# A change to a kernel

A Trainium2 kernel in raw Bass. Each change is traced through the code before it is run; then its result is given, and at the end why.

## The inputs

From the reference program:

~~~python
D_MODEL = 1024
BATCH = 1
SEQ = 512
DEPTH = 2
DEC_BATCH = 8
DEC_SEQ = 8
PAST_LEN = 2048
PAGE_SIZE = 128
N_EVEN = (DEPTH + 1) // 2
N_ODD = DEPTH // 2
RMS_EPS = 1e-6
D_A = D_MODEL // 2
POOL_WINDOWS = (2, 4, 8, 16)
POOL_GROUP = D_A // len(POOL_WINDOWS)
POOL_HIST = max(POOL_WINDOWS) - 1
H_B = 4
HD_B = 64
D_B = H_B * 2 * HD_B
Q_BLOCK = 128
D_C = D_MODEL // 2
CONV_W = 3
D_WINDOWS = ((128, 1), (512, 4), (2048, 16))
H_DG = 8
HD_D = 64
D_DG = H_DG * HD_D
D_FF = 4 * D_MODEL
D_IN_AB = D_A + 3 * D_B
D_IN_CD = 3 * D_C + 3 * len(D_WINDOWS) * D_DG
D_MIX_AB = D_A + D_B
D_MIX_CD = D_C + D_DG
kernel_name = "hybrid_pool_diffattn_shortconv_dilated_step"
_drawn_inputs = setup_inputs
def setup_inputs(seed: int = 0) -> dict:
    key = jax.random.key(seed)
    ks = jax.random.split(key, 24)
    f32 = jnp.float32
    n_pages = PAST_LEN // PAGE_SIZE
    n_pool = (DEC_BATCH * n_pages * 5) // 4
    def nrm(k, shape, scale=1.0):
        return jax.random.normal(k, shape, f32) * scale
    page_table = jax.random.permutation(ks[0], n_pool)[:DEC_BATCH * n_pages].reshape(DEC_BATCH, n_pages).astype(jnp.int32)
    d_bufs = [nrm(ks[1 + g], (N_ODD, DEC_BATCH, min(w, PAST_LEN), 2, H_DG, HD_D)) for g, (w, _) in enumerate(D_WINDOWS)]
    return {
        'x_prompt': nrm(ks[4], (BATCH, SEQ, D_MODEL)),
        'x_sample': nrm(ks[5], (DEC_BATCH, DEC_SEQ, D_MODEL)),
        'state_a_pool': nrm(ks[6], (N_EVEN, DEC_BATCH, POOL_HIST, D_A)),
        'cache_b_kv': nrm(ks[7], (N_EVEN, n_pool, PAGE_SIZE, 2, H_B, 2 * HD_B)),
        'state_c_conv': nrm(ks[8], (N_ODD, DEC_BATCH, CONV_W - 1, D_C)),
        'cache_d0_kv': d_bufs[0],
        'cache_d1_kv': d_bufs[1],
        'cache_d2_kv': d_bufs[2],
        'page_table': page_table,
        'norm_mix_g': 1.0 + nrm(ks[9], (DEPTH, D_MODEL), 0.05),
        'norm_mlp_g': 1.0 + nrm(ks[10], (DEPTH, D_MODEL), 0.05),
        'norm_out_g': 1.0 + nrm(ks[11], (D_MODEL,), 0.05),
        'w_in_ab': nrm(ks[12], (N_EVEN, D_MODEL, D_IN_AB), D_MODEL ** -0.5),
        'w_out_ab': nrm(ks[13], (N_EVEN, D_MIX_AB, D_MODEL), D_MIX_AB ** -0.5),
        'a_mix': nrm(ks[14], (N_EVEN, len(POOL_WINDOWS), POOL_GROUP, POOL_GROUP), POOL_GROUP ** -0.5),
        'a_scale': 1.0 + nrm(ks[15], (N_EVEN, D_A), 0.1),
        'b_lam': nrm(ks[16], (N_EVEN, 4, HD_B), 0.1),
        'b_subln_g': 1.0 + nrm(ks[17], (N_EVEN, 2 * HD_B), 0.05),
        'w_in_cd': nrm(ks[18], (N_ODD, D_MODEL, D_IN_CD), D_MODEL ** -0.5),
        'w_out_cd': nrm(ks[19], (N_ODD, D_MIX_CD, D_MODEL), D_MIX_CD ** -0.5),
        'c_conv_w': nrm(ks[20], (N_ODD, CONV_W, D_C), CONV_W ** -0.5),
        'w_up': nrm(ks[21], (DEPTH, D_MODEL, D_FF), D_MODEL ** -0.5),
        'w_down': nrm(ks[22], (DEPTH, D_FF, D_MODEL), D_FF ** -0.5),
    }
def setup_inputs(seed=0):
    import zlib
    import numpy as np
    out = dict(_drawn_inputs(seed))
    spreads = {}
    factors = {}
    for name, (base, spread) in spreads.items():
        noise = np.random.default_rng([zlib.crc32(name.encode()), seed]).standard_normal(out[name].shape)
        drawn = base * np.exp(spread * noise) if base else spread * noise
        out[name] = __import__('jax').numpy.asarray(drawn.astype(out[name].dtype))
    for name, factor in factors.items():
        out[name] = (out[name] * factor).astype(out[name].dtype)
    return out
~~~

## The kernel

This version passes the check below. Parts that the changes do not touch are left out, as marked.

~~~python
from contextlib import ExitStack, contextmanager
import numpy as np
import concourse.bass as bass
from concourse import mybir
F32 = mybir.dt.float32
F32R = mybir.dt.float32r
I32 = mybir.dt.int32
ALU = mybir.AluOpType
ACT = mybir.ActivationFunctionType
AX = mybir.AxisListType
ds = bass.ds
P = 128
D = 1024
KT_N = D // P
SEQ, NB, TS = 512, 8, 8
NS = NB * TS
N = SEQ + NS
NH = N // 2
# ... lines 19 to 23 left out
WIN, DIL = (128, 512, 2048), (1, 4, 16)
FF = 4 * D
T_AB, T_OA, T_M0 = 0, 16, 24
ROUNDS, MLP_T = 14, 68
T_CD = T_M0 + MLP_T
# ... lines 29 to 111 left out
def build(nc, a):
    with ExitStack() as ctx:
        sem = lambda name: ctx.enter_context(nc.semaphore(name))
        pp = [ctx.enter_context(nc.psum_tensor(f"pp{i}", [P, 1024], F32)) for i in range(4)]
        bank = [pp[i // 2][:, 512 * (i % 2):512 * (i % 2) + 512] for i in range(8)]
        halves = [pp[i][:, :].rearrange("p (h c) -> p h c", h=2)[:, :, 0:NH] for i in range(4)]
        acc = pp[0:2]
        acc_h = halves[0:2]
# ... lines 120 to 123 left out
        def at(name, word, words, dt=F32):
            assert word + words <= total, (name, word + words, total)
            return nc.alloc_sbuf_tensor_at(name, [P, words], dt, offset=base + 4 * word)
        def tiles(t, n, first=0):
            return t[:, first * N:(first + n) * N].rearrange("p (k n) -> p k n", n=N)
        W_X, W_A, W_B = 0, KT_N * N, 3 * KT_N * N
        W_RAW = W_B + 2 * KT_N * N
        W_W = W_RAW + 4096
        W_PROJ = W_W + 4096
        W_TMP = W_PROJ + 16 * N
        W_CONST = W_TMP + 6 * N
        W_G = W_CONST + NC_
        W_S = W_G + 64
# ... lines 137 to 140 left out
        ahk, alk, bhk, blk = (tiles(t, 8) for t in (a_hi, a_lo, b_hi, b_lo))
# ... lines 142 to 145 left out
        whi_v = [t[:, :].rearrange("p (k n) -> p k n", k=KT_N) for t in whi]
        wlo_v = [t[:, :].rearrange("p (k n) -> p k n", k=KT_N) for t in wlo]
        proj = at("proj", W_PROJ, 16 * N)
        pk = tiles(proj, 16)
        rnorm = at("rnorm", W_TMP, N)
        r_h = rnorm[:, :].rearrange("p (h c) -> p h c", h=2)
# ... lines 152 to 159 left out
        ident, ones = cc("ident"), cc("ones")
        G_MIX, G_MLP, G_OUT, G_SCALE, G_CONV, G_SUBLN, G_HEAD = 0, 16, 32, 40, 44, 56, 57
        W_V, W_K, W_Q, W_E = W_S, W_S + 2048, W_S + 3072, W_S + 6144
        W_QST = W_S + 7168
        W_STAT = W_TMP + 3 * N
# ... lines 165 to 169 left out
        kv_v = [t[:, :].rearrange("p (g v f) -> p g v f", g=4, v=2) for t in kvring]
# ... lines 171 to 173 left out
        q_s = qkv_s[:, :, 0:256].rearrange("p g (i n) -> p g i n", i=4)
        k_s = qkv_s[:, :, 256:512].rearrange("p g (i n) -> p g i n", i=4)
        v_s = qkv_s[:, :, 512:1024]
        e2 = [at(f"e{i}", W_E + 512 * i, 512) for i in range(2)]
        q_st = at("q_st", W_QST, 384)[:, :].rearrange("p (g i c) -> p g i c", g=3, i=4)
        neglam = at("neglam", W_QST + 384, 2)
        pages = nc.alloc_sbuf_tensor_at("pages", [1, P], I32, offset=base + 4 * (W_Q + 2928))
        lam_in = at("lam_in", W_E, 256)
        lam_t = at("lam_t", W_E + 256, 132)
        pt_l0 = [at(f"pt_l0{i}", W_K + 512 * i, 512) for i in range(2)]
# ... lines 184 to 195 left out
        orun0 = at("orun0", W_TMP + N, 1024)
        pool_a = at("pool_a", W_Q + 1024, 2 * 528)[:, :].rearrange("p (i c) -> p i c", i=2)
        pool_s = at("pool_s", W_Q + 1024 + 1056, 2 * 184)[:, :].rearrange("p (i b c) -> p i b c", i=2, b=NB)
        hist_f = at("hist_f", W_Q + 1024 + 1056 + 368, 480)[:, :].rearrange("p (g b c) -> p g b c", g=4, b=NB)
# ... lines 200 to 205 stand in the diff
        kt1 = at("kt1", W_B + 6144, 2048)[:, :].rearrange("p (i g n) -> p i g n", i=4, g=4)
        prod2 = [at(f"prod2{u}", W_B + 6144 + 512 * u, 512) for u in range(2)]
        qtok2 = at("qtok2", W_B + 7168, 512, F32R)
        qdup2 = at("qdup2", W_B + 6144 + 512, 512)
        qhi2, both2 = at("qhi2", W_B + 6144, 512, F32R), at("both2", W_B + 7808, NS, F32R)
        st2 = at("st2", W_B + 7680, P)
# ... lines 212 to 254 left out
        S_NEG, S_TMP, S_ALPHA, S_SUM, S_RUN, S_REC, S_COMB = 0, 9, 10, 19, 28, 32, 40
        samp0 = at("samp0", W_STAT, 512)
# ... lines 257 to 265 left out
        whi_ready, wlo_ready = sem("whi_ready"), sem("wlo_ready")
        tile_done, acc_free = sem("tile_done"), sem("acc_free")
        ahi_ready, a_ready = sem("ahi_ready"), sem("a_ready")
# ... lines 269 to 275 left out
        dve_step, pool_step = sem("dve_step"), sem("pool_step")
# ... lines 277 to 282 left out
        gains_q, qs_saved = sem("gains_or_q_ready"), sem("qs_saved")
        hist_ps, hist_done, rows_ps, rows_done, rows_out = (sem(n) for n in
            ("hist_ps", "hist_done", "rows_ps", "rows_done", "rows_out"))
# ... lines 286 to 292 left out
        S0 = {n: sem(f"sa0_{n}") for n in
              ("kv00", "kv01", "kv10", "kv11", "kv20", "kv21", "kv30", "kv31", "q", "kt_ps", "kt_a", "kt_d", "s", "neg", "e",
               "pt_ps", "pt", "o_ps", "o", "fin", "fin_ps", "fin_d")}
# ... lines 296 to 316 left out
        GO = (2, 1, 0)
# ... lines 318 to 327 left out
        NP, NB0 = NB // 2, 9
# ... lines 329 to 345 left out
        def each_pair(engine, body):
            body(0)
# ... lines 348 to 361 stand in the diff
                engine.wait_ge(semaphore, value)
        def keys_beside(j, i, keys, pages):
            if i < NB0 - 2:
# ... lines 365 to 381 stand in the diff
            src = a[f"cache_d{g}_kv"][0][b].rearrange("(i s) v h e -> i s v (h e)", s=DIL[g])[:, s_, kv, :]
            if kv == 0:
                if NK <= j < NK + 64:
                    eng.wait_ge(s1_kt_d, 1 + j - NK + 1)
                elif j >= NK:
                    eng.wait_ge(s1_kt_ps, 1 + j - NK + 1)
# ... lines 388 to 415 left out
        def _(sp):
            def unit(w, col, n, slot, wait=True):
                if wait:
                    sp.wait_ge(wlo_ready, 2 * n - 2)
                sp.dma_start(raw_v[slot].rearrange("p k j n -> p k (j n)"),
                             w.rearrange("(k p) n -> p k n", p=P)[:, :, ds(col, 256)]).then_inc(raw_loaded[slot], 16)
            def matrix(w, t0, n_tiles, first=0):
                if n_tiles // 4 - first == 1:
                    for s in range(2):
                        unit(w, 512 * first + 256 * s, t0 // 2 + 2 * first + s, s)
                    return
                with sp.Fori(first, n_tiles // 4) as i:
                    for s in range(2):
                        unit(w, i * 512 + 256 * s, i * 2 + t0 // 2 + s, s)
            def mlp_weights(L, t0, before_last=None):
# ... lines 431 to 449 left out
                with sp.Fori(1, 7) as i:
# ... lines 451 to 454 left out
                if before_last:
# ... lines 456 to 465 stand in the diff
                    for c in range(5):
                        n = 5 * T + c
# ... lines 468 to 470 left out
                        if c < 4:
                            src = k_buf[c][:, :] if kv == 0 else v_all[:, c, :]
                            v = out_p[0, 0].rearrange("t v h e -> t v (h e)")[:, kv, :]
                            if T == 0:
                                dst = v[P * c:P * c + P, :]
                            elif g == 0:
                                dst = v
                            elif g == 1:
                                dst = v.rearrange("(l r) f -> r l f", r=4)[c]
                            else:
                                dst = v.rearrange("(l c r) f -> c r l f", c=4, r=4)[c]
# ... lines 482 to 485 left out
                        else:
                            src = k_buf[c][0:NS, :] if kv == 0 else v_s[0:NS, g, :]
                            v = out_s[0].rearrange("b t v h e -> b t v (h e)")
                            dst = v[:, v.shape[1] - TS:, kv, :]
                        sp.dma_start(dst, src).then_inc(k_out[c] if kv == 0 else vout, 16)
            w_ab, w_oa = a["w_in_ab"][0], a["w_out_ab"][0]
# ... lines 492 to 496 left out
                             ).then_inc(s_x2[h], 16)
# ... lines 498 to 507 stand in the diff
            sp.dma_start(a_mix[:, :].rearrange("p (g d) -> p g d", g=4),
# ... lines 509 to 522 stand in the diff
            sp.wait_ge(S0["s"], NB0 * NP - 1)
            unit(w_oa, 256, T_OA // 2 + 1, 1)
            unit(w_oa, 512, T_OA // 2 + 2, 0)
            unit(w_oa, 768, T_OA // 2 + 3, 1)
# ... lines 527 to 589 left out
        def _(pe):
# ... lines 591 to 677 left out
            def token_major(T, k_tiles, v_tiles, g):
                for c in range(5):
                    for kv, (ps, done) in enumerate(((tk_ps, tk_done), (tv_ps, tv_done))):
                        bk = bank[4 + c % 2 + 2 * kv]
                        if c >= 2:
                            pe.wait_ge(done, 5 * T + c - 1)
                        rows = P if c < 4 else NS
                        for i in range(4):
                            tile = (k_tiles, v_tiles)[kv][:, i, :]
# ... lines 687 to 702 stand in the diff
                        pe.wait_ge(S["q"], j * 4 + 4)
# ... lines 704 to 745 stand in the diff
                    last = pe.matmul(out[:, 32 * b:32 * b + 32], orun[:, P * b:P * b + P], comb[:, b, :],
                                     start=True, stop=True)
                last.then_inc(fin_ps, 1)
            def transpose_x(k):
# ... lines 750 to 753 left out
                for t in range(5):
                    rows = P if t < 4 else NS
# ... lines 756 to 773 left out
            pe.transpose(bank[0][:, 0:57], gain_rows[0:57, :], ident[0:57, 0:57]).then_inc(gain_ps, 1)
            transpose_x(2)
            transpose_x(3)
            dense(lambda i: i, 1, ahk, alk, a_ready, 0, peel=True, before=opening)
            pe.wait_ge(s_hist, 32)
            for i in range(4):
# ... lines 780 to 792 stand in the diff
                h, qt = s // 4, s % 4
                if s >= 1:
                    pe.wait_ge(p_e, s)
                for m in range(2):
                    last = pe.matmul(P0_SCORES[:, 512 * m:512 * m + P * (qt + 1)],
                                     pk[64 * m:64 * m + 64, 4 + h, P * qt:P * qt + P],
# ... lines 799 to 855 left out
            def out_tile(T, ks, ready=None):
# ... lines 857 to 866 left out
                if ks[-1] == KT_N - 1:
                    last.then_inc(tile_done, 1)
            def mixed(k):
                pe.wait_ge(mix_lo, k + 1)
            def attended(k):
                pe.wait_ge(sub_l, k - 3)
                pe.wait_ge(b_ready, KT_N)
# ... lines 874 to 880 stand in the diff
# ... lines 881 to 1159 left out
        def _(dve):
# ... lines 1161 to 1164 left out
            def split_lo(G, q):
                j = q % 2
                dve.wait_ge(whi_ready, G * 4 + (q + 1))
                dve.tensor_tensor(wlo_v[j], raw_v[q // 2][:, :, j, :], whi_v[j].bitcast(F32),
                                  ALU.subtract).then_inc(wlo_ready, 1)
            def dense(group, n_groups, evac, post=None, peel=False, hook=None, static=False, last=False):
                def four(G, i):
                    for q in range(4):
                        dve.wait_ge(tile_done, G * 4 + (q + 1))
                        rooted = hook and q == 0 and isinstance(i, int) and i == 0
                        if rooted:
                            hook(G, q + 2)
                        evac(G, i, q)
                        if not (rooted or (last and q >= 2 and i == n_groups - 1)):
                            split_lo(*((G, q + 2) if q < 2 else (G + 1, q - 2)))
                        if post:
                            post(G, i, q)
                done = 0
                while done < n_groups and (static or n_groups - done == 1 or (peel and done == 0)):
                    four(group(done), done)
                    done += 1
                if done < n_groups:
                    with dve.Fori(done, n_groups) as i:
                        four(group(i), i)
# ... lines 1189 to 1196 left out
            def to_proj(group0=0):
                def evac(G, i, q):
                    dst = proj[:, ds(i * (4 * N) + (4 * group0 + q) * N, N)].rearrange("p (h c) -> p h c", h=2)
                    dve.tensor_tensor(dst, acc_h[q % 2], r_h, ALU.mult).then_inc(acc_free, 1)
                return evac
# ... lines 1202 to 1373 left out
            def token_major(T, g, parts=range(5)):
                for c in parts:
                    dve.wait_ge(tv_ps, 5 * T + c + 1)
                    if c == 0 and T:
# ... lines 1378 to 1395 stand in the diff
                        link(dve.tensor_tensor(sv, sv, mv[:, 0, ds(j * (-16) + 56, NS)], ALU.add))
                    if i == 0:
                        dve.tensor_reduce(neg(0), sb[:, 0:w], AX.X, ALU.max, negate=True).then_inc(S["neg"], 1)
                    else:
                        link(dve.tensor_reduce(tmp, sb[:, 0:w], AX.X, ALU.max, negate=True))
                        dve.wait_ge(S["neg"], j * NB0 + i)
                        dve.tensor_tensor(neg(i), tmp, neg(i - 1), ALU.min).then_inc(S["neg"], 1)
                def output(j, i):
                    al = stat[:, S_ALPHA + i:S_ALPHA + i + 1]
                    su = stat[:, S_SUM + i:S_SUM + i + 1]
                    run, o = stat[:, S_RUN + j:S_RUN + j + 1], orun[:, 2 * P * j:2 * P * j + 2 * P]
                    dve.wait_ge(S["o_ps"], j * NB0 + (i + 1))
                    at_least(dve, S["o"], j * NB0 + i)
                    if i == 0:
                        link(dve.tensor_copy(run, su))
                        dve.tensor_copy(o, OUTPUT).then_inc(S["o"], 1)
                    else:
# ... lines 1413 to 1430 stand in the diff
                    dve.tensor_copy(xk[:, k, :], pp[1 + k % 3][:, 0:N]).then_inc(x_ready, 1)
                if k == 1:
                    dve.wait_ge(gain_ps, 1)
                    dve.tensor_copy(gains[:, 0:57], bank[0][:, 0:57]).then_inc(gains_q, 1)
                    dve.wait_ge(gains_q, 1)
                    dve.tensor_scalar(dummy, ident[:, 0:1], 1.0, None, ALU.mult).then_inc(acc_free, 2)
# ... lines 1437 to 1440 left out
            def token_root():
# ... lines 1442 to 1446 left out
                dve.tensor_tensor(diag0[:, 0:SEQ].rearrange("p (t n) -> p t n", t=4),
                                  ident.unsqueeze(1).broadcast_to([P, 4, P]),
                                  r_tok0[:, 0:4].unsqueeze(2).broadcast_to([P, 4, P]), ALU.mult)
                dve.tensor_scalar(diag0[0:NS, SEQ:N], ident[0:NS, 0:NS], r_tok0[0:NS, 4:5], None,
                                  ALU.mult).then_inc(root_rows, 1)
            def row_root(G, q):
                dve.wait_ge(ms_ready, 1)
# ... lines 1454 to 1460 stand in the diff
            lt = lam_t[:, 0:128].rearrange("p (m d) -> p m d", m=2)
# ... lines 1462 to 1468 left out
            dve.tensor_scalar(gains[:, G_HEAD:G_HEAD + 1], gains[:, G_SUBLN:G_SUBLN + 1], 1.0 - LAM_INIT, None, ALU.mult)
# ... lines 1470 to 1481 stand in the diff
                nk = P * (qt + 1)
# ... lines 1483 to 1518 left out
            def combination(j0, j1):
# ... lines 1520 to 1523 left out
                dve.tensor_tensor(comb, cc("sel2").unsqueeze(1).broadcast_to([P, j1 - j0, 64]),
                                  rec.unsqueeze(2).broadcast_to([P, j1 - j0, 64]), ALU.mult).then_inc(S0["fin"], 1)
            def head_low(h):
                dve.wait_ge(sub_h, h + 1)
# ... lines 1528 to 1534 stand in the diff
            dve.wait_ge(S0["fin_ps"], 2)
# ... lines 1536 to 1538 left out
            last.then_inc(S0["fin_d"], 1)
# ... lines 1540 to 1836 left out
        def _(act):
            def split_hi(G, q, free=True):
                j = q % 2
                if j == 0:
                    late = 2 * (q < 2) * sum(G >= (t + MLP_T) // 4 for t in T_MLP) if isinstance(G, int) else 0
                    act.wait_ge(raw_loaded[q // 2], (G - late) * 16 + 16)
                act.activation(whi_v[j], raw_v[q // 2][:, :, j, :], ACT.Copy).then_inc(whi_ready, 1)
            def dense(group, n_groups, post=None, peel=False, hook=None, static=False, last=False):
                def four(G, i):
                    for q in range(4):
                        act.wait_ge(tile_done, G * 4 + (q + 1))
                        if not (last and q >= 2 and i == n_groups - 1):
                            split_hi(*((G, q + 2) if q < 2 else (G + 1, q - 2)))
                        if hook and q == 0 and isinstance(i, int) and i == 0:
                            hook()
                        if post:
                            post(G, i, q)
                done = 0
                while done < n_groups and (static or n_groups - done == 1 or (peel and done == 0)):
                    four(group(done), done)
                    done += 1
                if done < n_groups:
                    with act.Fori(done, n_groups) as i:
                        four(group(i), i)
# ... lines 1861 to 1998 left out
            def token_major(T, parts=range(5)):
                for c in parts:
                    act.wait_ge(tk_ps, 5 * T + c + 1)
                    if T > 1 and c == 4:
                        act.wait_ge(kout1[4], 16 * K1_STORES[T - 1][4])
# ... lines 2004 to 2033 stand in the diff
# ... lines 2034 to 2038 left out
            def square_x(n):
                h, t = n // 5, n % 5
                rows = P if t < 4 else NS
# ... lines 2042 to 2046 left out
                act.activation(square0[0:rows, :], x_tok[0:rows, t, 512 * h:512 * h + 512], ACT.Square,
                               accum_out=sums0[0:rows, h, t:t + 1]).then_inc(r0_sums, 1)
# ... lines 2049 to 2063 left out
            act.activation(r_tok0, r_tok0, ACT.Sqrt).then_inc(sqrt_ready, 1)
# ... lines 2065 to 2072 stand in the diff
                nk = P * (qt + 1)
# ... lines 2074 to 2076 left out
                for m in range(2):
                    last = act.activation(e4[u][m][:, 0:nk], P0_SCORES[:, 512 * m:512 * m + nk], ACT.Exp,
                                          bias=neg0[:, u, m:m + 1], accum_out=sum0[:, u, m:m + 1])
# ... lines 2080 to 2086 left out
            def prompt_work(m):
# ... lines 2088 to 2104 left out
            def prompt_square(n):
                act.wait_ge(p_o, n + 1)
                act.activation(square_h, o_0[:, n // 4, P * (n % 4):P * (n % 4) + P], ACT.Square,
                               accum_out=sums_h[:, n:n + 1]).then_inc(sub_sq, 1)
            def head_high(h):
                act.wait_ge(sub_t, h + 1)
                act.activation(ohk[:, 4 + h, 0:SEQ], HEADS[h], ACT.Copy,
                               scale=gains[:, G_HEAD:G_HEAD + 1]).then_inc(sub_h, 1)
# ... lines 2113 to 2119 stand in the diff
            act.activation(o_sq, o_0[:, :, SEQ:N], ACT.Square).then_inc(ss_sq, 1)
# ... lines 2121 to 2129 left out
            def group_exp(it, bk):
                g, c, par, heads, keys = items1[it]
# ... lines 2132 to 2251 left out
        def _(pool):
            steps = Tally()
# ... lines 2254 to 2256 left out
            def sum_squares(f, n=KT_N):
                for k in range(n):
                    pool.wait_ge(xsq_ready, 8 * f + k - 7)
                    src = zbuf[:, N * (k % 2):N * (k % 2) + N]
                    if k == 0:
                        pool.wait_ge(ms_ready, f)
                        pool.tensor_copy(sqsum[:, :], src).then_inc(sqs_done, 1)
                    else:
                        pool.wait_ge(sqs_done, 8 * f + k - 8)
                        pool.tensor_tensor(sqsum[:, :], sqsum[:, :], src, ALU.add).then_inc(sqs_done, 1)
# ... lines 2267 to 2274 stand in the diff
                    for u in range(2):
                        for hf in range(2):
                            if j or u or hf:
                                pool.wait_ge(S0["q"], j * 4 + 2 * u + hf)
                            at_ = 16 * u + 8 * hf
# ... lines 2280 to 2288 stand in the diff
                if e >= 2:
                    pool.wait_ge(s1_s, last_of(e - 2) + 1)
                for hf in range(2):
                    pool.tensor_copy(q_st1[e % 2][64 * hf:64 * hf + 64, groups, :, 8 * hf:8 * hf + 8],
                                     q_s[64 * hf:64 * hf + 64, groups, :, 8 * b:8 * b + 8]).then_inc(s1_q, 1)
                    pool.wait_ge(s1_q, 2 * e + hf + 1)
            def copy(dst, src):
                pool.dma_start(dst, src).then_inc(outs[3], 16)
            pool.memset(sqsum[:, 0:32], 0.0)
            pool.memset(q_st0, 0.0)
            pool.memset(q_st, 0.0).then_inc(q_zero, 1)
# ... lines 2300 to 2306 stand in the diff
                u = pk[:, g, 0:SEQ]
                us = pk[:, g, SEQ:N].rearrange("p (b c) -> p b c", b=NB)
# ... lines 2309 to 2320 left out
                pool.tensor_scalar(ms, ms, 1.0 / w, None, ALU.mult)
# ... lines 2322 to 2331 stand in the diff
                o = o_0[:, h, 0:SEQ].rearrange("p (t n) -> p t n", t=4)
# ... lines 2333 to 2431 left out
    for name, shape in _SHAPES:
# ... lines 2433 to 2437 left out
~~~

## The check

Each version is built for the chip and then run in the instruction-level simulator with its race detector on. The run must end, and the outputs must be finite and agree with the reference within bounds. A version can fail by a data race, a semaphore race, a deadlock, NaN or inf, wrong values, a read of memory that it has not written, or a refusal by the build. The simulator fills memory that was never written with NaN and refuses most reads of bytes that still belong to an earlier tile.

## Change 1, to the kernel above

~~~diff
--- before.py
+++ after.py
@@ -200,6 +200,10 @@
         q_st0 = at("q_st0", W_B + 8704, P)[:, :].rearrange("p (g i c) -> p g i c", g=1, i=4)
         staged = [[q_st[:, 0:1, :, :], q_st[:, 1:2, :, :]], [q_st[:, 2:3, :, :], q_st0]]
         kt_sa = [t[:, :].rearrange("p (i g n) -> p i g n", i=4, g=4) for t in kt_l0]
+        early_k, early_v = ([at(f"early_{n}{i}", W_B + o + 2048 * i, 2048)[:, :].rearrange("p (g f) -> p g f", g=4)
+                             for i in range(2)] for n, o in (("k", 0), ("v", 4096)))
+        kt_early = [at("kt_early0", W_V, 2048)[:, :].rearrange("p (i g n) -> p i g n", i=4, g=4),
+                    at("kt_early1", W_PROJ + 12 * N, 2048)[:, :].rearrange("p (i g n) -> p i g n", i=4, g=4)]
         NK, NV = 5, 7
         kring1 = [at(f"kring1{i}", W_B + 512 * i, 512) for i in range(NK)]
         vring1 = [at(f"vring1{i}", W_B + 512 * (NK + i), 512) for i in range(NV)]
@@ -348,14 +352,22 @@
             with engine.Fori(1, NP - 1) as j:
                 body(j)
             body(NP - 1)
-        SCORES, WEIGHTS, OUTPUT = bank[2], bank[3], bank[6][:, 0:2 * P]
+        EARLY = NB0 - 1
+        AB_TILES = (4, 5, 6, 7, 0, 1, 2, 3) + tuple(range(8, 16))
+        EARLY_STEPS = [(0, i) for i in range(EARLY)]
+        LATER_STEPS = [(0, EARLY)] + [(j, i) for j in range(1, NP) for i in range(NB0)]
+        early = lambda j, i: j == 0 and i < EARLY
+        SCORES, OUTPUT = (bank[2], bank[7]), bank[6][:, 0:2 * P]
+        WEIGHTS = (bank[3], bank[6][:, 2 * P:4 * P])
+        keys_bank = lambda j, i, p: bank[(4 if early(j, i) else 0) + p % 2]
+        keys_buffer = lambda j, i: (kt_early if early(j, i) else kt_sa)[i % 2]
         P0_SCORES, P0_WEIGHTS, P0_OUTPUT = pp[2], bank[7], bank[7][:, 0:P]
         HEADS = (bank[7], bank[5], bank[7], bank[5])
         def chunks(i):
             return ((0, P, 0), (P, P, 1)) if i < NB0 - 1 else ((0, NS, None),)
         def beside(m, first, stage, last):
             for s in range(last + 1):
-                if m == first + 7 * s // 4:
+                if m == first + 7 + 5 * s // 4:
                     stage(s)
         def at_least(engine, semaphore, value):
             if not isinstance(value, int) or value > 0:
@@ -365,17 +377,31 @@
                 keys(j, i + 1, pages)
             elif i == NB0 - 1 and j < NP - 1:
                 keys(j + 1, 0, pages)
+        def page_of(eng, j, i, p):
+            return eng.value_load(pages[0:1, ds(j * 32 + (16 * (p // 2) + 2 * i + p % 2), 1)], min_val=0,
+                                  max_val=a["cache_b_kv"].shape[1] - 1)
+        def load_early(eng, i, v):
+            if i >= 2 and v:
+                eng.wait_ge(S0["o_ps"], i - 1)
+            elif i >= 2:
+                eng.wait_ge(S0["kt_ps"], 4 * (i - 1))
+            for p in range(4):
+                page = page_of(eng, 0, i, p)
+                eng.dma_start((early_v if v else early_k)[i % 2][:, p, :],
+                              a["cache_b_kv"][0][ds(page, 1), :, v, :, :].rearrange("o t h e -> (o t) (h e)")
+                              ).then_inc(S0[f"kv{2 * v + i % 2}{p // 2}"], 16)
         def load_block(eng, j, i):
-            if i >= 4 or not isinstance(j, int) or j:
+            if isinstance(j, int) and j == 1 and i < 4:
+                eng.wait_ge(*((S0["kt_ps"], 4 * EARLY), (S0["o_ps"], EARLY), (tile_done, T_AB + 16), (tile_done, T_AB + 16))[i])
+            else:
                 eng.wait_ge(S0["o_ps"], j * NB0 + (i - 3 if i >= 4 else i - 4))
             for p in range(4):
-                page = eng.value_load(pages[0:1, ds(j * 32 + (16 * (p // 2) + 2 * i + p % 2), 1)], min_val=0,
-                                      max_val=a["cache_b_kv"].shape[1] - 1)
+                page = page_of(eng, j, i, p)
                 eng.dma_start(kvring[i % 4][:, 1024 * p:1024 * p + 1024],
                               a["cache_b_kv"][0][ds(page, 1)].rearrange("o t v h e -> (o t) (v h e)")
                               ).then_inc(S0[f"kv{i % 4}{p // 2}"], 16)
         def loaded(j, i):
-            return (2 * j + i // 4 + 1) * 32
+            return (2 * j + 2 + i // 4 + 1) * 32
         def load_page(eng, kv, j):
             g, b, cols = STEPS[PAGE_STEP[j]]
             s_ = cols[j - PAGE0[PAGE_STEP[j]]]
@@ -456,10 +482,13 @@
                     before_last()
                 down_four(7, 1)
             def cache_blocks():
-                def pair(j):
-                    for i in range(2 if isinstance(j, int) and j == 0 else 0, NB0 - 1):
+                for i in range(4, EARLY):
+                    load_block(sp, 1, i)
+                with sp.Fori(2, NP) as j:
+                    for i in range(EARLY):
                         load_block(sp, j, i)
-                each_pair(sp, pair)
+            def ab_unit(n):
+                unit(w_ab, (512, 768, 0, 256, 1024, 1280, 1536, 1792)[n], n, n % 2, wait=(n >= 2))
             def store_tokens(T, out_p, out_s, g):
                 k_buf, k_out = (k_tok1, kout1) if T else (k_tok, kout)
                 for kv, done in ((0, tk_done), (1, tv_done)):
@@ -498,10 +527,10 @@
             sp.dma_start(con[:, 0:P], a["consts"][:, 0:P]).then_inc(s_const, 16)
             half_x(0)
             sp.wait_ge(s_const, 16)
-            unit(w_ab, 0, 0, 0, wait=False)
+            ab_unit(0)
             sp.wait_ge(s_x2[0], 32)
             half_x(1)
-            unit(w_ab, 256, 1, 1, wait=False)
+            ab_unit(1)
             sp.dma_start(con[:, P:NC_], a["consts"][:, P:NC_]).then_inc(s_rest, 16)
             sp.dma_start(lam_in[:, :], a["b_lam"][0].rearrange("a d -> (a d)").partition_broadcast(P)).then_inc(s_lam, 16)
             sp.dma_start(hist_tok[0:120, :], a["state_a_pool"][0].rearrange("b t c -> (b t) c")).then_inc(s_hist, 16)
@@ -509,14 +538,28 @@
                          a["a_mix"][0].rearrange("g c d -> c g d")).then_inc(s_hist, 16)
             sp.dma_start(pages[0:1, :], a["page_table"].rearrange("(o b) n -> o (b n)", o=1)).then_inc(s_page, 16)
             sp.wait_ge(s_page, 16)
-            load_block(sp, 0, 0)
-            load_block(sp, 0, 1)
-            matrix(w_ab, T_AB, 16, first=1)
+            for i in range(2):
+                load_early(sp, i, 0)
+                load_early(sp, i, 1)
+            ab_unit(2)
+            ab_unit(3)
+            load_early(sp, 2, 0)
+            ab_unit(4)
+            load_early(sp, 3, 0)
+            for i in range(2, EARLY):
+                load_early(sp, i, 1)
+                if i + 2 < EARLY:
+                    load_early(sp, i + 2, 0)
+                if i in (3, 5, 7):
+                    ab_unit(5 + (i - 3) // 2)
+            load_block(sp, 1, 0)
+            load_block(sp, 1, 1)
             sp.wait_ge(rows_done, 1)
             sp.dma_start(a["new_pool_prompt"][0, 0], e2[0][49:64, :]).then_inc(rows_out, 16)
             sp.dma_start(a["new_pool_sample"][0][:, 7:15, :], e2[0][NS:P, :]).then_inc(rows_out, 16)
+            load_block(sp, 1, 2)
+            load_block(sp, 1, 3)
             store_tokens(0, a["new_bkv_prompt"], a["new_bkv_sample"], 0)
-            sp.wait_ge(tile_done, T_AB + 16)
             cache_blocks()
             sp.wait_ge(S0["s"], NB0 * NP - 2)
             unit(w_oa, 0, T_OA // 2, 0)
@@ -687,16 +730,19 @@
                             src = proj_cols(tile[:, 0:SEQ], g, c) if c < 4 else tile[:, SEQ:N]
                             last = pe.transpose(bk[0:rows, P * i:P * i + P], src, ident)
                         last.then_inc(ps, 1)
-            def sample_attention(other_work):
+            def sample_attention(steps, other_work):
                 S = S0
                 def keys(j, i, pages):
                     for p in pages:
                         if p % 2 == 0:
-                            pe.wait_ge(S[f"kv{i % 4}{p // 2}"], loaded(j, i))
+                            if early(j, i):
+                                pe.wait_ge(S[f"kv{i % 2}{p // 2}"], (i // 2 + 1) * 32)
+                            else:
+                                pe.wait_ge(S[f"kv{i % 4}{p // 2}"], loaded(j, i))
                         at_least(pe, S[("kt_a", "kt_d")[p % 2]], j * 16 + (2 * i + p // 2))
+                        src = early_k[i % 2][:, p, :] if early(j, i) else kv_v[i % 4][:, p, 0, :]
                         for t in range(4):
-                            last = pe.transpose(bank[p % 2][:, P * t:P * t + P],
-                                                kv_v[i % 4][:, p, 0, P * t:P * t + P], ident)
+                            last = pe.transpose(keys_bank(j, i, p)[:, P * t:P * t + P], src[:, P * t:P * t + P], ident)
                         last.then_inc(S["kt_ps"], 1)
                 def scores(j, i):
                     if i == 0:
@@ -704,42 +750,49 @@
                     if i < NB0 - 1:
                         pe.wait_ge(S["kt_a"], j * 16 + (2 * i + 2))
                         pe.wait_ge(S["kt_d"], j * 16 + (2 * i + 2))
+                    elif j == 0:
+                        pe.wait_ge(qs_saved, 2)
                     for u in range(2):
                         for t in range(4):
-                            keys_ = kt_sa[i % 2][:, t, 2 * u:2 * u + 2, :] if i < NB0 - 1 else k_s[:, 0, t, :]
-                            last = pe.matmul(SCORES[32 * t:32 * t + 32, 0:2 * P if i < NB0 - 1 else NS],
+                            keys_ = keys_buffer(j, i)[:, t, 2 * u:2 * u + 2, :] if i < NB0 - 1 else k_s[:, 0, t, :]
+                            last = pe.matmul(SCORES[early(j, i)][32 * t:32 * t + 32, 0:2 * P if i < NB0 - 1 else NS],
                                              staged[u][j % 2][:, 0, t, :], keys_, start=(u == 0), stop=(u == 1))
                     last.then_inc(S["s"], 1)
                 def weights(j, i):
                     pe.wait_ge(S["e"], j * NB0 + (i + 1))
                     for n, (at_, _, _) in enumerate(chunks(i)):
-                        last = pe.transpose(WEIGHTS[:, P * n:P * n + P], e2[i % 2][:, at_:at_ + P], ident)
+                        last = pe.transpose(WEIGHTS[early(j, i)][:, P * n:P * n + P], e2[i % 2][:, at_:at_ + P], ident)
                     last.then_inc(S["pt_ps"], 1)
                 def values(j, i):
                     pe.wait_ge(S["pt"], j * NB0 + (i + 1))
                     at_least(pe, S["o"], j * NB0 + i)
                     parts = chunks(i)
                     for u in range(2):
+                        if early(j, i):
+                            pe.wait_ge(S[f"kv{2 + i % 2}{u}"], (i // 2 + 1) * 32)
                         for n, (_, w, p) in enumerate(parts):
-                            v = v_s[0:NS, 0, :] if p is None else kv_v[i % 4][:, 2 * u + p, 1, :]
+                            v = (v_s[0:NS, 0, :] if p is None else early_v[i % 2][:, 2 * u + p, :] if early(j, i)
+                                 else kv_v[i % 4][:, 2 * u + p, 1, :])
                             for t in range(4):
                                 last = pe.matmul(OUTPUT[32 * t:32 * t + 32, P * u:P * u + P],
                                                  pt_l0[i % 2][0:w, P * n + 32 * t:P * n + 32 * t + 32],
                                                  v[:, P * t:P * t + P], start=(n == 0), stop=(n == len(parts) - 1))
                     last.then_inc(S["o_ps"], 1)
-                keys(0, 0, (0, 1, 2, 3))
-                for j in range(NP):
-                    for i in range(NB0):
-                        scores(j, i)
-                        keys_beside(j, i, keys, (0, 1))
-                        if i:
-                            values(j, i - 1)
-                        elif j:
-                            values(j - 1, NB0 - 1)
-                        keys_beside(j, i, keys, (2, 3))
-                        other_work(NB0 * j + i)
-                        weights(j, i)
-                values(NP - 1, NB0 - 1)
+                if steps == EARLY_STEPS:
+                    keys(0, 0, (0, 1, 2, 3))
+                for j, i in steps:
+                    scores(j, i)
+                    keys_beside(j, i, keys, (0, 1))
+                    if i and (j, i) != LATER_STEPS[0]:
+                        values(j, i - 1)
+                    elif j:
+                        values(j - 1, NB0 - 1)
+                    keys_beside(j, i, keys, (2, 3))
+                    other_work(NB0 * j + i)
+                    weights(j, i)
+                if steps == EARLY_STEPS:
+                    ab_tile(T_AB + 12)
+                values(*steps[-1])
             def sample_finish(out, orun, comb, fin, fin_ps):
                 pe.wait_ge(fin, 1)
                 for b in range(NB):
@@ -780,13 +833,24 @@
                 last = pe.transpose(bank[6][:, P * i:P * i + 120], hist_tok[0:120, P * i:P * i + P],
                                     ident[0:120, 0:120])
             last.then_inc(hist_ps, 1)
-            pe.wait_ge(acc_free, 2 + T_AB + 4)
+            def ab_tile(T):
+                pe.wait_ge(wlo_ready, T + 1)
+                pe.wait_ge(acc_free, T + 1)
+                for k in range(KT_N):
+                    for n, (w, m) in enumerate(((whi_v, ahk), (whi_v, alk), (wlo_v, ahk))):
+                        for h in range(2):
+                            last = pe.matmul(acc_h[T % 2][:, h, :], w[T % 2][:, k, :], m[:, k, NH * h:NH * h + NH],
+                                             start=(k == 0 and n == 0), stop=(k == KT_N - 1 and n == 2))
+                last.then_inc(tile_done, 1)
+            pe.wait_ge(hist_done, 1)
+            sample_attention(EARLY_STEPS, lambda m: ab_tile(T_AB + 4 + m))
             for i in range(4):
                 last = pe.transpose(bank[7][:, P * i:P * i + P], pk[:, i, N - P:N], ident)
             last.then_inc(rows_ps, 1)
-            dense(lambda i: i + 1, 3, ahk, alk, a_ready, 0)
+            for T in range(T_AB + 13, T_AB + 16):
+                ab_tile(T)
             pe.wait_ge(acc_free, 2 + T_AB + 16)
-            pe.wait_ge(hist_done, 1)
+            pe.wait_ge(S0["o"], EARLY)
             pe.wait_ge(rows_done, 1)
             token_major(0, pk[:, 8:12, :], pk[:, 12:16, :], 0)
             def prompt_scores(s):
@@ -874,7 +938,7 @@
             pe.wait_ge(gains_q, 2)
             pe.wait_ge(tk_done, 5)
             pe.wait_ge(tv_done, 5)
-            sample_attention(prompt_work)
+            sample_attention(LATER_STEPS, prompt_work)
             out_tile(T_OA, (0,), mixed)
             combine_samples(1)
             head_columns(3)
@@ -1378,18 +1442,18 @@
                         dve.wait_ge(vout, 16 * V_STORES[T - 1])
                     dst, rows = (v_all[:, c, :], P) if c < 4 else (v_s[0:NS, g, :], NS)
                     dve.tensor_copy(dst, bank[6 + c % 2][0:rows, :]).then_inc(tv_done, 1)
-            def sample_attention(orun, stat, other_work):
+            def sample_attention(steps, orun, stat, other_work):
                 S = S0
                 neg = lambda i: stat[:, S_NEG + i:S_NEG + i + 1]
                 tmp = stat[:, S_TMP:S_TMP + 1]
                 def keys(j, i, pages):
                     for p in pages:
                         dve.wait_ge(S["kt_ps"], j * 32 + (4 * i + p + 1))
-                        dve.tensor_copy(kt_sa[i % 2][:, :, p, :], bank[1].rearrange("p (i n) -> p i n", i=4)
-                                        ).then_inc(S["kt_d"], 1)
+                        dve.tensor_copy(keys_buffer(j, i)[:, :, p, :],
+                                        keys_bank(j, i, p).rearrange("p (i n) -> p i n", i=4)).then_inc(S["kt_d"], 1)
                 def maximum(j, i):
                     dve.wait_ge(S["s"], j * NB0 + (i + 1))
-                    sb, w = SCORES, 2 * P if i < NB0 - 1 else NS
+                    sb, w = SCORES[early(j, i)], 2 * P if i < NB0 - 1 else NS
                     if i == NB0 - 1:
                         sv = sb[:, 0:NS]
                         mv = cc("selfm").rearrange("p (g n) -> p g n", g=3)
@@ -1413,18 +1477,20 @@
                         link(dve.scalar_tensor_tensor(out=run, in0=run, scalar=al, in1=su, op0=ALU.mult, op1=ALU.add))
                         dve.scalar_tensor_tensor(out=o, in0=o, scalar=al, in1=OUTPUT, op0=ALU.mult,
                                                  op1=ALU.add).then_inc(S["o"], 1)
-                keys(0, 0, (1, 3))
-                for j in range(NP):
-                    for i in range(NB0):
-                        maximum(j, i)
-                        keys_beside(j, i, keys, (1,))
-                        if i:
-                            output(j, i - 1)
-                        elif j:
-                            output(j - 1, NB0 - 1)
-                        keys_beside(j, i, keys, (3,))
-                        other_work(NB0 * j + i)
-                output(NP - 1, NB0 - 1)
+                if steps == EARLY_STEPS:
+                    keys(0, 0, (1, 3))
+                for j, i in steps:
+                    maximum(j, i)
+                    keys_beside(j, i, keys, (1,))
+                    if i and (j, i) != LATER_STEPS[0]:
+                        output(j, i - 1)
+                    elif j:
+                        output(j - 1, NB0 - 1)
+                    keys_beside(j, i, keys, (3,))
+                    other_work(NB0 * j + i)
+                if steps == EARLY_STEPS:
+                    ab_result(T_AB + 12)
+                output(*steps[-1])
             for k in range(KT_N + 1):
                 if k < KT_N:
                     dve.wait_ge(xt_ps, k + 1)
@@ -1454,7 +1520,7 @@
                 link(dve.tensor_copy(rnorm[:, :], pp[2][:, 0:N]))
                 split_lo(G, q)
             token_root()
-            dense(lambda i: i, 1, to_proj(), peel=True, hook=row_root)
+            dense(lambda i: i, 1, to_proj(1), peel=True, hook=row_root)
             dve.wait_ge(s_rest, 16)
             dve.wait_ge(s_lam, 16)
             lv = lam_in[:, :].rearrange("p (m s d) -> p m s d", m=2, s=2)
@@ -1470,12 +1536,19 @@
             dve.wait_ge(hist_ps, 1)
             dve.tensor_copy(hist_f.rearrange("p g b c -> p g (b c)"),
                             bank[6].rearrange("p (g w) -> p g w", g=4)[:, :, 0:120]).then_inc(hist_done, 1)
+            dve.wait_ge(acc_free, 2 + T_AB + 4)
+            dve.tensor_scalar(proj[:, 4 * N:8 * N], proj[:, 4 * N:8 * N], 0.125, None, ALU.mult).then_inc(gains_q, 1)
+            def ab_result(T):
+                if T_AB + 6 <= T + 1 < T_AB + 16:
+                    split_lo((T + 1) // 4, (T + 1) % 4)
+                dve.wait_ge(tile_done, T + 1)
+                dst = pk[:, AB_TILES[T - T_AB], :].rearrange("p (h c) -> p h c", h=2)
+                dve.tensor_tensor(dst, acc_h[T % 2], r_h, ALU.mult).then_inc(acc_free, 1)
+            sample_attention(EARLY_STEPS, orun0, samp0, lambda m: ab_result(T_AB + 4 + m))
             dve.wait_ge(rows_ps, 1)
             dve.tensor_copy(e2[0][:, :], bank[7]).then_inc(rows_done, 1)
-            dense(lambda i: i + 1, 2, to_proj(1))
-            dense(lambda i: i + 3, 1, to_proj(3), last=True)
-            dve.wait_ge(acc_free, 2 + T_AB + 16)
-            dve.tensor_scalar(proj[:, 4 * N:8 * N], proj[:, 4 * N:8 * N], 0.125, None, ALU.mult).then_inc(gains_q, 1)
+            for T in range(T_AB + 13, T_AB + 16):
+                ab_result(T)
             token_major(0, 0)
             def prompt_stage(s):
                 qt, u = s % 4, s % 2
@@ -1528,7 +1601,7 @@
                 dve.scalar_tensor_tensor(out=olk[:, 4 + h, 0:SEQ], in0=HEADS[h], scalar=head_gain,
                                          in1=ohk[:, 4 + h, 0:SEQ].bitcast(F32), op0=ALU.mult,
                                          op1=ALU.subtract).then_inc(sub_l, 1)
-            sample_attention(orun0, samp0, prompt_work)
+            sample_attention(LATER_STEPS, orun0, samp0, prompt_work)
             dve.wait_ge(S0["o"], NB0 * NP)
             combination(NP - 1, NP)
             head_low(1)
@@ -2004,30 +2077,34 @@
                     rows = P if c < 4 else NS
                     act.activation((k_tok1 if T else k_tok)[c][0:rows, :], bank[4 + c % 2][0:rows, :],
                                    ACT.Copy).then_inc(tk_done, 1)
-            def sample_attention(stat, other_work):
+            def sample_attention(steps, stat, other_work):
                 S = S0
                 def keys(j, i, pages):
                     for p in pages:
                         act.wait_ge(S["kt_ps"], j * 32 + (4 * i + p + 1))
-                        act.activation(kt_sa[i % 2][:, :, p, :], bank[0].rearrange("p (i n) -> p i n", i=4),
+                        act.activation(keys_buffer(j, i)[:, :, p, :],
+                                       keys_bank(j, i, p).rearrange("p (i n) -> p i n", i=4),
                                        ACT.Copy).then_inc(S["kt_a"], 1)
-                keys(0, 0, (0, 2))
-                for j in range(NP):
-                    for i in range(NB0):
-                        keys_beside(j, i, keys, (0,))
-                        neg, w = stat[:, S_NEG + i:S_NEG + i + 1], 2 * P if i < NB0 - 1 else NS
-                        act.wait_ge(S["neg"], j * NB0 + (i + 1))
-                        at_least(act, S["pt_ps"], j * NB0 + i)
-                        act.activation(e2[i % 2][:, 0:w], SCORES[:, 0:w], ACT.Exp, bias=neg,
-                                       accum_out=stat[:, S_SUM + i:S_SUM + i + 1]).then_inc(S["e"], 1)
-                        if i:
-                            act.activation(stat[:, S_ALPHA + i:S_ALPHA + i + 1],
-                                           stat[:, S_NEG + i - 1:S_NEG + i], ACT.Exp, bias=neg, scale=-1.0)
-                        keys_beside(j, i, keys, (2,))
-                        act.wait_ge(S["pt_ps"], j * NB0 + (i + 1))
-                        n, rows = len(chunks(i)), P if i < NB0 - 1 else NS
-                        act.activation(pt_l0[i % 2][0:rows, 0:P * n], WEIGHTS[0:rows, 0:P * n],
-                                       ACT.Copy).then_inc(S["pt"], 1)
+                if steps == EARLY_STEPS:
+                    keys(0, 0, (0, 2))
+                for j, i in steps:
+                    keys_beside(j, i, keys, (0,))
+                    neg, w = stat[:, S_NEG + i:S_NEG + i + 1], 2 * P if i < NB0 - 1 else NS
+                    act.wait_ge(S["neg"], j * NB0 + (i + 1))
+                    at_least(act, S["pt_ps"], j * NB0 + i)
+                    act.activation(e2[i % 2][:, 0:w], SCORES[early(j, i)][:, 0:w], ACT.Exp, bias=neg,
+                                   accum_out=stat[:, S_SUM + i:S_SUM + i + 1]).then_inc(S["e"], 1)
+                    if i:
+                        act.activation(stat[:, S_ALPHA + i:S_ALPHA + i + 1],
+                                       stat[:, S_NEG + i - 1:S_NEG + i], ACT.Exp, bias=neg, scale=-1.0)
+                    keys_beside(j, i, keys, (2,))
+                    if steps == EARLY_STEPS:
+                        other_work(i)
+                    act.wait_ge(S["pt_ps"], j * NB0 + (i + 1))
+                    n, rows = len(chunks(i)), P if i < NB0 - 1 else NS
+                    act.activation(pt_l0[i % 2][0:rows, 0:P * n], WEIGHTS[early(j, i)][0:rows, 0:P * n],
+                                   ACT.Copy).then_inc(S["pt"], 1)
+                    if steps != EARLY_STEPS:
                         other_work(NB0 * j + i)
             for m, n in enumerate(("norm_mix_g", "norm_mlp_g")):
                 act.dma_start(gain_rows[16 * m:16 * m + 16, :],
@@ -2065,8 +2142,13 @@
             dense(lambda i: i, 1, peel=True)
             act.wait_ge(lam_d, 1)
             act.activation(lam_t[:, 130:132], lam_t[:, 128:130], ACT.Exp).then_inc(lam_e, 1)
-            dense(lambda i: i + 1, 2)
-            dense(lambda i: i + 3, 1, last=True)
+            def ab_weights(T):
+                if T_AB + 6 <= T < T_AB + 16:
+                    act.wait_ge(tile_done, T - 1)
+                    split_hi(T // 4, T % 4)
+            sample_attention(EARLY_STEPS, samp0, lambda m: ab_weights(T_AB + 5 + m))
+            for T in range(T_AB + 13, T_AB + 16):
+                ab_weights(T)
             token_major(0)
             def prompt_exp(s):
                 qt, u = s % 4, s % 2
@@ -2113,7 +2195,7 @@
             act.wait_ge(rows_out, 32)
             act.wait_ge(kout[0], 16)
             act.wait_ge(kout[1], 16)
-            sample_attention(samp0, prompt_work)
+            sample_attention(LATER_STEPS, samp0, prompt_work)
             split_hi(T_OA // 4, 1)
             act.activation(dummy_a, ident[:, 0:1], ACT.Sqrt)
             act.wait_ge(S0["fin_d"], 1)
@@ -2267,8 +2349,7 @@
             def save_samples(g, qb, kb):
                 pool.tensor_copy(q_s[:, g, :, :], pk[:, qb:qb + 4, SEQ:N]).then_inc(qs_saved, 1)
                 pool.tensor_copy(k_s[:, g, :, :], pk[:, kb:kb + 4, SEQ:N]).then_inc(qs_saved, 1)
-            def stage_queries():
-                pool.wait_ge(qs_saved, 2)
+            def stage_queries(pairs):
                 def stage(j):
                     if j >= 2:
                         pool.wait_ge(S0["s"], NB0 * (j - 1))
@@ -2280,9 +2361,9 @@
                             pool.tensor_copy(staged[u][j % 2][64 * hf:64 * hf + 64, :, :, at_:at_ + 8],
                                              q_s[64 * hf:64 * hf + 64, 0:1, :, 8 * (2 * j + u):8 * (2 * j + u) + 8]
                                              ).then_inc(S0["q"], 1)
-                for j in range(NP):
+                for j in pairs:
                     stage(j)
-                pool.wait_ge(S0["q"], 4 * NP)
+                pool.wait_ge(S0["q"], 4 * (pairs[-1] + 1))
             def stage_group(e):
                 b, gi = e % 8, e // 8
                 groups = slice(0, 3) if gi == 1 else slice(1, 2)
@@ -2300,7 +2381,13 @@
             pool.wait_ge(q_zero, 1)
             copy(a["new_pool_sample"][0][:, 0:7, :], a["state_a_pool"][0][:, 8:15, :])
             link(pool.memset(pool_a[:, :, 0:16], 0.0))
+            pool.wait_ge(gains_q, 2)
+            pool.tensor_copy(q_s[:, 0, :, :], pk[:, 4:8, SEQ:N]).then_inc(qs_saved, 1)
+            pool.wait_ge(qs_saved, 1)
+            stage_queries((0, 1))
             pool.wait_ge(hist_done, 1)
+            pool.wait_ge(acc_free, 2 + T_AB + 12)
+            pool.tensor_copy(k_s[:, 0, :, :], pk[:, 8:12, SEQ:N]).then_inc(qs_saved, 1)
             pool.wait_ge(rows_ps, 1)
             for g in range(4):
                 w = 2 << g
@@ -2322,10 +2409,8 @@
                 link(pool.tensor_scalar(m[:, 16 + w - 1:528], m[:, 16 + w - 1:528], 1.0 / w, None, ALU.mult))
                 pool.tensor_tensor(us, ms, us, ALU.subtract)
                 pool.tensor_tensor(u, m[:, 16:528], u, ALU.subtract).then_inc(pm_ready, 1)
-            pool.wait_ge(gains_q, 2)
-            save_samples(0, 4, 8)
             pool.wait_ge(pm_ready, 4)
-            stage_queries()
+            stage_queries((2, 3))
             def normalize(h):
                 if h == 0:
                     pool.wait_ge(sub_i, 1)
~~~

### Trace

1. The diff, in order.
 - Allocations: `early_k`/`early_v` at W_B+0..8191; `kt_early` at W_V and at W_PROJ+12N.
 - Banks for early steps (j=0, i<8): keys in 4/5, SCORES in 7, OUTPUT in 6[0:256], WEIGHTS in 6[256:512].
 - `beside`: the first m moves by 7.
 - SP: `load_early`, `load_block(1,i)`, `loaded`+2, `ab_unit` column order, `cache_blocks`.
 - PE, DVE, ACT: `sample_attention` is split into EARLY_STEPS and LATER_STEPS, with `ab_tile`, `ab_result` and `ab_weights` between.
 - Pool: q saved early, k saved after 12 results, staging in two halves.

2. Column order. `ab_unit` columns 512, 768, 0, 256, 1024... give T=0..3 → proj tiles 4..7, T=4..7 → tiles 0..3, T=8..15 → tiles 8..15. `to_proj(1)` and `AB_TILES` agree. The 0.125 scale hits tiles 4..7 after `acc_free` 6 (2 + 4 results), so q is complete before `gains_q` reaches 2.

3. Weight pipeline. By the end of the first dense group T=0..5 are split. `ab_result(5)` splits 6 and `ab_result(14)` splits 15. `split_lo(T+1)` overwrites the buffer read by tile T-1, and the previous `ab_result(T-1)` waited `tile_done` T. `ab_weights(T)` waits `tile_done` T-1, which is tile T-2 complete, the last reader of that whi buffer. `ab_tile(T)` waits `acc_free` T+1, meaning 2 + (T-1) results, so tile T-2's acc half has been read. T=5 needs 6 and T=12 needs 13; both arise.

4. DMA counts. Each kv semaphore gets four early blocks of 32 per u, 128 in all. `loaded(1,0)` = 5·32 = 160 = 128+32; `loaded(1,4)` = 192; `loaded(2,0)` = 224. Could two loads share a semaphore in flight? `load_early(2)` K waits `kt_ps` 4 (all pages of block 0 transposed, so PE saw 32); V waits `o_ps` 1. `load_block(1,0)` waits `kt_ps` 32 and `(1,1)` waits `o_ps` 8. `(1,4)` waits `o_ps` 10, which is block (1,0) finished. `(2,0)` waits 14, block (1,4). No overlap.

5. Does SP stall a cycle? Before `ab_unit(5)` stand `kt_ps` 16 and `o_ps` 2, both raised by PE step 2, while ACT first needs unit 5 at m=5 (T=10). `ab_unit(5)` also needs `wlo_ready` 8, from `ab_result(6)` at m=2, and block 6 keys are wanted only at step 5. `ab_unit(6)` needs `wlo_ready` 10 (m=4); it holds back V of block 6, wanted at step 7. At the end, `ab_result(12)` splits 13, which needs whi 14, from `ab_weights(13)` after ACT's loop; that needs `tile_done` 12, already raised at m=7. No cycle.

6. `kt_early1` lies on proj tiles 12..15 (2048 of 2304 words). Tile 12 is written by `ab_result(12)`, which waits `tile_done` 13. PE issues `ab_tile(12)` after `scores(0,7)`, the last reader, and the Trainium skill's TensorE page says matmuls complete in program order. Closed.

7. Pool. `stage_queries((0,1))` follows `qs_saved` 1. k is copied after `acc_free` 14, i.e. T=0..11, which covers tiles 8..11 and also 0..3. Tiles 0..3 are modified only after `rows_ps`, so PE has read them. q_s occupies W_Q+0..255 and k_s +256..511, below `pool_a` at +1024. PE's (0,8) step waits `qs_saved` 2.

8. Boundary between the passes. `keys_beside(0,7)` does nothing; `(0,8)` prepares keys (1,0) in `kt_sa`, banks 0/1. Values and output of (0,7) run at the end of the early pass, and the first later step skips them. Before `token_major`, PE waits `S0["o"]` 8 (bank 6 read) and `acc_free` 18. `rows_done` overwrites e2[0] after `rows_ps`, hence after weights (0,6). With `beside`, m now starts at 8; whether every `first` is at least 1 lies in left-out lines of `prompt_work`.

9. Bank 6 holds two live items early. Can PE write WEIGHTS(i) while DVE reads OUTPUT(i-1)? The PE order at step i is `scores(i)`, keys p=0,1, `values(i-1)`, keys p=2,3, `ab_tile(4+i)`, `weights(i)`. The DVE order is `maximum(i)`, keys p=1, `output(i-1)`, keys p=3, `ab_result(4+i)`.
 At i=1, `output(0,0)` waits `o_ps` 1, copies bank 6[0:256] and raises `o` to 1. PE then reaches `weights(0,1)`. Its waits after `values(0,0)`, besides those of keys p=2 of block 2 on SP's load and ACT's copy, are:
 - keys p=3 of block 2: `kt_d` ≥ 2·2+1 = 5, met by the p=1 copy, before `output`;
 - `ab_tile(5)`: `wlo_ready` 6 from the first dense group, `acc_free` 6 from tile 3's result;
 - `weights`: `e` ≥ 2, from ACT after `neg` 2, from `maximum(0,1)`, before `output`.
 None comes from DVE at or after `output(0,0)`. `S["o"]` is next awaited in `values(0,1)`, one step later.

10. The middle trip, i=4: `ab_tile(8)` waits `wlo_ready` 9 (split in `ab_result(7)`, step 3) and `acc_free` 9 (tile 6's result, step 2); `e` 5 follows `neg` 5. Again nothing after `output(0,3)`. At i=7 there are no keys at all; `ab_tile(11)` waits 12 and 12, both from earlier DVE steps. The same gap leaves ACT's WEIGHTS copy, which waits only `pt_ps`, unordered with DVE's OUTPUT read.

11. Are the columns enough separation? The bytes differ, 0..255 against 256..511. Both span all four quadrants of one bank, and the skill's PSUM page says collisions go by bank × quadrant, disjoint columns included, reads against reads too. The opposite order is covered: `values(i)` waits `pt`, so ACT has read WEIGHTS(i), and `o` i. In practice `ab_tile`'s 48 matmuls sit between, so an actual overlap is unlikely; the separation is by duration, not by a semaphore. The old WEIGHTS was bank 3, apart from bank 6.

12. Forecast: counts, weight buffers, page loads and the handover close. What stays open is PE `weights(i)`, and ACT's copy of it, against DVE `output(i-1)` in bank 6, ordered by nothing on every trip from i=1. A detector that judges by ordering would report it; one that needs real overlap would let it through. The likeliest failure is a PSUM bank conflict.

Verdict before the run: it fails with a data race (chance of passing: 46 in 100).

### Result

The version failed with a data race.

~~~text
PsumBankConflict: PSUM bank conflict (core 0): PE WRITE(pp3) and the earlier DVE READ(pp3) both use PSUM bank 6, partitions 0-31, and nothing orders them: the earlier instruction is DVE instruction #53 and engine PE is only synchronized with DVE instructions through #51.
Prior Instruction I-15173 : DVE TensorCopy wait:S[dve_step]>=9 out=[dt.float32@orun0_103_set:[[1024, 128], [1, 256]]] in=[dt.float32@pp3_set:[[1024, 128], [1, 256]]]  update:S[sa0_o]++1
Current Instruction I-3543 :  PE Matmult wait:S[sa0_e]>=2 out=[dt.float32@pp3_set+256:[[1024, 128], [1, 128]]] in=[dt.float32@con_66_set:[[1656, 128], [1, 128]], dt.float32@e1_82_set:[[512, 128], [1, 128]]] start_tensor_calc=True stop_tensor_calc=True is_transpose=True tile_size=(128, 128) tile_position=(0, 0) 
~~~

## Trying a fix

Step 9 found it: I-3543 is PE's transpose of `weights(0, 1)`, waiting only `sa0_e` 2; I-15173 is DVE's copy of `OUTPUT` in `output(0, 0)`. Both use bank 6. `weights` must wait for `sa0_o` at i; `sa0_pt_ps` then carries that order to ACT's copy.

~~~diff
--- before.py
+++ after.py
@@ -761,4 +761,6 @@
                 def weights(j, i):
                     pe.wait_ge(S["e"], j * NB0 + (i + 1))
+                    if early(j, i):
+                        at_least(pe, S["o"], i)
                     for n, (at_, _, _) in enumerate(chunks(i)):
                         last = pe.transpose(WEIGHTS[early(j, i)][:, P * n:P * n + P], e2[i % 2][:, at_:at_ + P], ident)
~~~

DVE's `output(0, i-1)` needs `o_ps` i, which PE raises in `values(0, i-1)` before `weights(0, i)`, so the new wait closes no cycle. Its next increment of `o` needs `o_ps` i+1, later than this wait. ACT follows through `pt_ps`, and `values(0, i)` already waits `pt` and `o`. The remaining risk is a fault the conflict hid: the reused memory at `W_V`, `W_B` or `W_TMP`, or a `first` in the left-out `prompt_work`. Chance of passing: 72 in 100.

The patched version passed the check.

The patched version passed the simulator's check; it was not run on a chip. The added wait on `S["o"]` cures the fault: PE's early transposes into bank 6 now follow DVE's read, and ACT's copy follows through `pt_ps`. It gives up only the freedom of `weights(0, i)` to run beside `output(0, i-1)`; `ab_tile` still runs first. The risks named in reused memory and in `first` rested partly on left-out lines, and the check reported none.

## Why change 1 failed

The rule that decides the case is on the Trainium skill's PSUM page: two engines on one bank and quadrant must be ordered, even at disjoint columns. Before the change `WEIGHTS` was bank 3 and `OUTPUT` bank 6, so these accesses never met in one bank.

On a chip the PSUM page gives `PSUM_COLLISION` and wrong data if the accesses overlap. `ab_tile`'s 48 matmuls stand between them, so whether they would overlap is not settled (not run).

The trace in hindsight. The forecast was right, by the true cause. Steps 9 and 11 decided it, and both hold: step 9 named the pair and PE's last news of DVE, and step 11 supplied the bank × quadrant rule.

Recounted and confirmed: `loaded(1,0)` = 160, `acc_free` 13 for T=12, 2048 of 2304 words, 48 matmuls.

Step 7's address for `q_s` and `k_s` rests on left-out lines; step 8 says so of `first`. Step 11's "unlikely" is a guess on timing.

The result settles step 12's doubt: the detector judges by ordering. The patched version adds the wait on `S["o"]`, which also closes the ACT copy named in step 10.

To carry over. When a change moves a second buffer into a PSUM bank that another engine uses, check that waits order the new accesses, reads as well as writes, against that engine's accesses to the same bank and quadrant, one way or the other, whatever the columns.
